# A change to a kernel

A Trainium2 kernel in Tile. Each change is traced through the code before it is run; then its result is given, and at the end why.

## The inputs

From the reference program:

~~~python
D_MODEL = 1024
BATCH = 1
SEQ = 128
DEPTH = 2
DEC_BATCH = 1
DEC_SEQ = 512
PAST_LEN = 128
GRID_W = 64
N_SSD_LAYERS = (DEPTH + 1) // 2
N_FNET_LAYERS = DEPTH // 2
SSD_HEAD_DIM = 64
SSD_HEADS = D_MODEL // SSD_HEAD_DIM
D_SSD = SSD_HEADS * SSD_HEAD_DIM
SSD_STATE = 128
SSD_GROUPS = 4
SSD_CONV = 5
SSD_CHUNK = 128
CONF_CH = D_MODEL
CONF_KERNEL = 31
FNET_GROUPS = 8
D_FF = ((8 * D_MODEL // 3 + 127) // 128) * 128
FFN_CONV = 3
N_MOD = 6
EPS = 1e-6
D_XBC = D_SSD + 2 * SSD_GROUPS * SSD_STATE
D_IN = D_SSD + D_XBC + 2 * SSD_HEADS + 2 * CONF_CH
DT_MIN = 1e-3
DT_MAX = 1e-1
kernel_name = "hybrid_ssd_conformer_fnet_prefix_step"
~~~

The reference program's inputs, by name, type and shape:

~~~text
x_prompt: float32 [1, 128, 1024]
x_sample: float32 [1, 512, 1024]
c: float32 [1, 1024]
state_ssd: float32 [1, 1, 2, 16, 64, 128]
c_ctx: float32 [1024]
w_mod: float32 [2, 1024, 6144]
b_mod: float32 [2, 6144]
g_mix: float32 [2, 1024]
g_ffn: float32 [2, 1024]
w_in: float32 [1, 1024, 5152]
ssd_conv_w: float32 [1, 5, 2048]
ssd_conv_b: float32 [1, 2048]
ssd_dt_bias: float32 [1, 2, 16]
ssd_a_log: float32 [1, 2, 16]
ssd_d: float32 [1, 16]
ssd_norm: float32 [1, 1024]
conf_conv_w: float32 [1, 31, 1024]
conf_conv_b: float32 [1, 1024]
conf_ln_g: float32 [1, 1024]
conf_ln_b: float32 [1, 1024]
w_out: float32 [1, 2048, 1024]
fnet_w: float32 [1, 1024, 1024]
fnet_b: float32 [1, 1024]
ffn_w_up: float32 [2, 1024, 5632]
ffn_conv_w: float32 [2, 3, 3, 5632]
ffn_w_down: float32 [2, 2816, 1024]
norm_f: float32 [1024]
~~~

## The kernel

This version passes the check below. Parts that the changes do not touch are left out, as marked.

~~~python
from contextlib import ExitStack
import numpy as np
import concourse.bass as bass
import concourse.tile as tile
from concourse import mybir
F32 = mybir.dt.float32
F32R = mybir.dt.float32r
I32 = mybir.dt.int32
AF = mybir.ActivationFunctionType
ALU = mybir.AluOpType
MULT, ADD, SUB, MIN, MAX = ALU.mult, ALU.add, ALU.subtract, ALU.min, ALU.max
P = 128
D = 1024
KD = D // P
NP_, NS = 128, 512
T = NP_ + NS
D_FF = 2816
NFF = D_FF // P
GRID_W = 64
ROWS = NS // GRID_W
EPS = 1e-6
CK = 31
LOW = 2000
DTAT = 1
ZMID = 0
CPAIRS = ((0,), (1, 2), (3, 4), (5, 6), (7,))
DTAT2 = 4
SCPE = (0,)
MODPE = {}
CROW = 12
VMODS = {}
YMODS = (1,) * 8
UMODS = (3, 3, 3, 3, 2, 2, 0, 0)
GPRE = {6: 9, 7: 14}
GPOST = {0: 15, 1: 15, 2: 16, 3: 16, 4: 17, 5: 17}
EPOOL = (0, 1)
LNY = {1: "mean", 3: "rstd"}
MRAW = 3
MODS0 = ({1: 2, 3: 2, 5: 2, 9: 2}, ((2,) * 8, (2,) * 8, (0,) * 8))
MODS1 = ({j: 1 for j in range(8)}, ((0,) * 8,) * 3)
MODSF = (1,) * 8
FB = 9
FIRST = (0, NFF, 1)
CHUNKS = ((6, 0), (7, 2), (5, 2), (4, 4))
ZFIRST = 0
ZLEAD = 1
PAD = CK // 2
UW = PAD + NP_ + PAD + NS
OW = UW - PAD
SB = NP_ + PAD
COLS = ((0, NP_, 0), (NP_, NS, 1))
BASE = 192
ALL = (0, 1, T)
SEGS = ((0, 1, 320), (320, 1, 320))
GAP = 2
TG = T + GAP
GAPPED = ((0, 1, 320), (320, 1, TG - 320))
RUNS = ((0, 3, P), (P, 2, P))
def size(s):
    return s[1] * s[2]
def flat(ap, s):
    return ap if s[1] == 1 else ap.rearrange("p (r w) -> p r w", w=s[2])
def tok(ap, s):
    t0, n, w = s
    return ap[:, t0:t0 + w] if n == 1 else ap[:, 0:T].rearrange("p (r w) -> p r w", w=w)[:, t0 // w::2, :]
def part(ps, s, off=0, sub=None):
    o = (512 if s[0] else 512 - size(s) if s != ALL else BASE) + off
    sub = sub or s
    return flat(ps[:, o:o + size(sub)], sub)
def pieces(s):
    t0, n, w = s
    if n > 1:
        return [((0, 1, w), 0, 0), ((2 * w, n - 1, w), w, 1)] if t0 == 0 else [(s, 0, 1)]
    out = []
    for c0, cn, j in COLS:
        lo, hi = max(t0, c0), min(t0 + w, c0 + cn)
        if lo < hi:
            out.append(((lo, 1, hi - lo), lo - t0, j))
    return out
_VEC = [
    ("g_mix", 2 * 8), ("g_ffn", 2 * 8), ("conf_ln_g", 8), ("ssd_norm", 8), ("norm_f", 8),
    ("b_mod", 2 * 48), ("ssd_conv_w", 5 * 16), ("ssd_conv_b", 16),
    ("conf_conv_w", CK * 8), ("conf_conv_b", 8), ("conf_ln_b", 8), ("fnet_b", 8),
]
NGAIN = 56
VOFF = {}
# ... lines 87 to 90 left out
NV = _o
def build(nc, A, O, dbg=None):
    with tile.TileContext(nc) as tc, ExitStack() as st:
        _body(nc, tc, st, A, O, dbg or {})
def _body(nc, tc, st, A, O, dbg):
    PS = bass.MemoryType.PSUM
    one = st.enter_context(tc.tile_pool(name="one", bufs=1))
    wp = st.enter_context(tc.tile_pool(name="wp", bufs=3))
    big = st.enter_context(tc.tile_pool(name="big", bufs=1))
    sm = st.enter_context(tc.tile_pool(name="sm", bufs=2))
    dr = st.enter_context(tc.tile_pool(name="dr", bufs=1, space=bass.MemoryType.DRAM))
    V, S, G, PE = nc.vector, nc.scalar, nc.gpsimd, nc.tensor
    def acc():
        return pools["acc"].tile([P, 1024], F32, tag="acc", name="acc")
    def misc():
        return pools["misc"].tile([P, 512], F32, tag="misc", name="misc") if "misc" in pools else acc()[:, 0:512]
    pools, open_ = {}, []
    def set_banks(accs, small):
        while open_:
            open_.pop().__exit__(None, None, None)
        pools.clear()
        for name, n in (("acc", accs), ("misc", small)):
            if n:
                open_.append(tc.tile_pool(name=f"{name}{accs}", bufs=n, space=PS))
                pools[name] = open_[-1].__enter__()
    set_banks(3, 2)
    cond = one.tile([P, KD, 2], F32, name="cond")
    S.dma_start(cond, A["cond"])
    vec = one.tile([P, NV], F32, name="vec")
    S.dma_start(vec, A["vec"])
    con = one.tile([P, 3 * P], F32, name="con")
# ... lines 122 to 124 left out
    V.tensor_scalar_mul(vec[:, 0:NGAIN], vec[:, 0:NGAIN], -0.5 / D)
    def vc(name, i):
        return vec[:, VOFF[name] + i:VOFF[name] + i + 1]
    def vs(name, i, n):
        return vec[:, VOFF[name] + i:VOFF[name] + i + n]
    ones = one.tile([P, P], F32, name="ones")
    V.memset(ones, 1.0)
    eps = one.tile([P, 1], F32, name="eps")
    V.memset(eps, EPS)
    def big_tile(dt, name, n=T):
        return big.tile([P, KD, TG], dt, tag="big", name=name, bufs=2)[:, :, 0:n]
    def x_tile(name):
        return big.tile([P, KD, T], F32, tag="bigx", name=name)
    def u_tile(dt, name):
        return big.tile([P, KD * UW + PAD], dt, tag="bigu", name=name)
    def mark(name):
        if "_mark" in dbg:
            dbg["_mark"](name, nc.get_next_instruction_name())
    def dump(name, ap):
        if name in dbg:
            nc.sync.dma_start(dbg[name], ap)
    def weights(src, m, k0=0, nk=KD):
        raw = wp.tile([P, nk, P], F32, tag="raw", name="raw", bufs=5)
        nc.sync.dma_start(raw, src[m][:, k0:k0 + nk, :])
        return split(raw)
    def split(raw, pool=wp, tags=("wh", "wl"), bufs=3):
        shape = list(raw.shape)
        wh = pool.tile(shape, F32R, tag=tags[0], name="wh", bufs=bufs)
        S.copy(wh, raw)
        wl = pool.tile(shape, F32R, tag=tags[1], name="wl", bufs=bufs)
        G.tensor_tensor(wl, raw, wh.bitcast(F32), op=SUB)
        return wh, wl
    def mtile_k(ps, w, act, k, n, segs=SEGS):
        (wh, wl), (ah, al) = w, act
        for p, (wt, at) in enumerate(((wh, ah), (wh, al), (wl, ah))):
            for s in segs:
                PE.matmul(part(ps, s), lhsT=wt[:, k, :], rhs=tok(at, s), start=(k == 0 and p == 0), stop=(k == n - 1 and p == 2))
    def mtile(ps, w, acts, segs=SEGS):
        for k, act in enumerate(acts):
            mtile_k(ps, w, act, k, len(acts), segs)
    def acts_of(h, l, ks=range(KD)):
        return [(h[:, k, :], l[:, k, :]) for k in ks]
    sc_ = one.tile([P, KD, 2], F32, name="sc_")
    S.activation(sc_, cond, AF.Silu)
    modc = [one.tile([P, 48, 2], F32, name=f"modc{l}") for l in range(2)]
    modA = [[one.tile([P, KD, 2], F32, name=f"A{l}{w}") for w in range(2)] for l in range(2)]
    def mod_tensor(pool, l, w):
        raw = pool.tile([P, KD, P], F32, tag="raw", name="mraw", bufs=MRAW if pool is not wp else 5)
        nc.sync.dma_start(raw, A["w_mod"][l][w])
        ps = misc()
        for k in range(KD):
            PE.matmul(ps[0:2, 0:P], lhsT=sc_[:, k, :], rhs=raw[:, k, :], start=(k == 0), stop=(k == KD - 1))
        mr = sm.tile([P, 384], F32, tag="sqt", name="mrow", bufs=3)[0:2, 0:P]
        S.copy(mr, ps[0:2, 0:P])
        def columns():
            pt = misc()
            PE.transpose(pt[:, 0:2], mr, ident[0:2, 0:2])
            V.tensor_scalar(modc[l][:, w, :], pt[:, 0:2], vc("b_mod", 48 * l + w), None, op0=ADD)
        return columns
    def cond_rows(pool, **kw):
        rows = [pool.tile([P, D], F32, name=f"crow{j}", **kw) for j in range(2)]
        for j in range(2):
            nc.sync.dma_start(rows[j], A["condr"][j:j + 1, :].broadcast_to([P, D]))
        return rows
    def mod_vector(raw, junk, crow, l, i):
        nc.sync.dma_start(raw, A["w_modT"][l][P * i:P * i + P, :])
        n = D // junk.shape[-1]
        m = sm.tile([P, 4], F32, tag="mm", name="mm")
        for j in range(2):
            for o in range(n):
                cs_ = slice(D // n * o, D // n * (o + 1))
                V.scalar_tensor_tensor(junk, in0=raw[:, cs_], scalar=1.0, in1=crow[j][:, cs_], op0=MULT, op1=MULT,
                                       accum_out=m[:, 2 * o + j:2 * o + j + 1])
        b = vc("b_mod", 48 * l + i)
        if n == 1:
            V.tensor_scalar(modc[l][:, i, :], m[:, 0:2], b, None, op0=ADD)
        else:
            V.scalar_tensor_tensor(modc[l][:, i, :], in0=m[:, 0:2], scalar=b, in1=m[:, 2:4], op0=ADD, op1=ADD)
    def mod_scale(l, which, gname, ks=slice(0, KD)):
        a = modA[l][which]
        k0, n = ks.start, ks.stop - ks.start
        V.scalar_tensor_tensor(a[:, ks, :], in0=modc[l][:, 24 * which + 8 + k0:24 * which + 8 + k0 + n, :], scalar=1.0,
                               in1=vs(gname, 8 * l + k0, n)[:, :, None].broadcast_to([P, n, 2]), op0=ADD, op1=MULT)
        return a
    def rsqrt_table(after):
        t = sm.tile([P, 1], F32, tag="gb", name="tab")
        S.activation(t, after, AF.Abs_reciprocal_sqrt, scale=0.0, bias=eps)
    def rstd(ps, out):
        n = out.shape[-1]
        y = sm.tile([P, 384], F32, tag="sqt", name="ry", bufs=3)[:, 0:n]
        S.activation(y, ps, AF.Abs_reciprocal_sqrt, scale=1.0 / D, bias=eps)
        V.tensor_tensor(out, y, y, op=MULT)
        V.scalar_tensor_tensor(out, in0=ps, scalar=D * EPS, in1=out, op0=ADD, op1=MULT)
        V.scalar_tensor_tensor(out, in0=out, scalar=-3.0 * D, in1=y, op0=ADD, op1=MULT)
    def square_tile(s):
        return flat(sm.tile([P, 384], F32, tag="sqt", name="sqt", bufs=3)[:, 0:size(s)], s)
    class SumSq:
        def __init__(self, bc=None):
            self.a = sm.tile([P, T], F32, tag="ssq", name="ssq", bufs=1)
            self.last = {}
            self.bc = bc or sm.tile([P, T], F32, tag="yss", name="bc", bufs=1)
        def add(self, x_ap, k, s):
            if k == 0:
                t = tok(self.a, s)
            else:
                t = square_tile(s)
            S.activation(t, tok(x_ap, s), AF.Square)
            if k == KD - 1:
                self.last[s] = t
            elif k:
                V.tensor_tensor(tok(self.a, s), tok(self.a, s), t, op=ADD)
        def finish(self, s, o):
            ps = misc()[:, 0:size(s)]
            for i, a in enumerate((tok(self.a, s), self.last[s])):
                PE.matmul(flat(ps, s), lhsT=ones, rhs=a, start=(i == 0), stop=(i == 1))
            bc = self.bc[:, o:o + size(s)]
            rstd(ps, bc)
            return bc
    def temp(name, n=T):
        return sm.tile([P, TG], F32, tag="hmt", name=name, bufs=2)[:, 0:n]
    def modulated(t, x, bc, a, k, s):
        for sub, o, j in pieces(s):
            V.scalar_tensor_tensor(tok(t, sub), in0=tok(x[:, k, :], sub), scalar=a[:, k, j:j + 1],
                                   in1=flat(bc[:, o:o + size(sub)], sub), op0=MULT, op1=MULT)
    def norm_split(x, bc, a, sh, k, xh, xl, s, gap=0):
        t = temp("hmt")
        modulated(t, x, bc, a, k, s)
        for sub, o, j in pieces(s):
            to = (sub[0] + j * gap, *sub[1:])
            S.activation(tok(xh[:, k, :], to), tok(t, sub), AF.Identity, bias=sh[:, k, j:j + 1])
            V.scalar_tensor_tensor(tok(xl[:, k, :], to), in0=tok(t, sub), scalar=sh[:, k, j:j + 1],
                                   in1=tok(xh[:, k, :], to).bitcast(F32), op0=ADD, op1=SUB)
    def residual(x, m, ps, gt, s):
        for sub, o, j in pieces(s):
            last = V.scalar_tensor_tensor(tok(x[:, m, :], sub), in0=part(ps, s, o, sub), scalar=gt[:, m, j:j + 1],
                                          in1=tok(x[:, m, :], sub), op0=MULT, op1=ADD)
        return last
    def product(src, k0, acts, segs, after, tiles=range(KD)):
        for m in tiles:
            ps = acc()
            mtile(ps, weights(src, m, k0, len(acts)), acts, segs)
            after(m, ps)
    def ffn_norm(l, x):
        a2, sh2 = modA[l][1], modc[l][:, 24:32, :]
        xh, xl = big_tile(F32R, "xh"), big_tile(F32R, "xl")
        def then(bc, s):
            mark(f"ffnorm{l}")
            if s[0] == 0:
                mod_scale(l, 1, "g_ffn")
            for k in range(KD):
                norm_split(x, bc, a2, sh2, k, xh, xl, s)
        return xh, xl, then
    def by_segment(src, k0, acts, x, gt, segs, then):
        ss = SumSq()
        for i, s in enumerate(segs):
            def after(m, ps):
                residual(x, m, ps, gt, s)
                ss.add(x[:, m, :], m, s)
                if m == 0:
                    rsqrt_table(x[:, m, s[0]:s[0] + 1])
            product(src, k0, acts, (s,), after)
            then(ss.finish(s, i * size(segs[0])), s)
    def transition(src, k0, acts, x, after, gt, then):
        n = len(acts) // 2
        product(src, k0, acts[:n], SEGS, after)
        by_segment(src, k0 + n, acts[n:], x, gt, SEGS, then)
# ... lines 291 to 294 left out
    zero = one.tile([P, KD * GAP], F32, name="zero")
# ... lines 296 to 300 left out
    with tc.tile_pool(name="sp", bufs=1) as sp:
        for k in range(0, KD, 2):
            nc.sync.dma_start(xin[:, k:k + 2, 0:T], A["xT"][:, k:k + 2, :])
        crow = cond_rows(sp)
        rsqrt_table(eps)
        junk = sp.tile([P, D], F32, name="junk0")
        ss = SumSq()
        for k in range(KD):
            for s in SEGS:
                ss.add(xin[:, k, :], k, s)
        bc0 = ss.bc
        for s in SEGS:
            ss.finish(s, s[0])
        for t in crow:
            S.activation(t, t, AF.Silu)
        def first_weights(src, m):
            raw = wp.tile([P, KD, src.shape[-1]], F32, tag="raw", name="raw", bufs=5)
            nc.sync.dma_start(raw, src[m])
            return split(raw, sp, (f"fh{m}", f"fl{m}"), 1)
        mods = {}
        def mod_start(k):
            if k < KD:
                mods[k] = [mod_tensor(sp, 0, w) for w in ((k, 8 + k) if k in SCPE else (k,))]
                if k not in SCPE:
                    raw = sp.tile([P, D], F32, tag="rawv", name="rawv", bufs=MRAW)
                    mod_vector(raw, junk, crow, 0, 8 + k)
        def norm_tile(k):
            if k < KD:
                for f in mods[k]:
                    f()
                mod_scale(0, 0, "g_mix", slice(k, k + 1))
                norm_split(xin, bc0, a1, sh, k, xh, xl, ALL, GAP)
# ... lines 333 to 341 left out
        pd, pg0, pa0 = (ps for ps, _ in first)
    dump("xh", xh.bitcast(F32)[:, :, 0:T])
    mx = tc.tile_pool(name="mx", bufs=1)
    mxp = mx.__enter__()
    def t640(name):
        return mxp.tile([P, TG], F32, tag="t640", name=name, bufs=5)
    def chunk(c):
        o = P * c + (GAP if c else 0)
        return slice(o, o + P)
    mark("dt")
    rows = mxp.tile([P, 80], F32, name="rows")
    S.dma_start(rows, A["rows"].broadcast_to([P, 80]))
    dtb, alog, dsk = rows[:, 0:32], rows[:, 32:64], rows[:, 64:80]
    def s160(name):
        return mxp.tile([P, 5, 32], F32, name=name)
    dtr = temp("dtr", TG)
    S.copy(dtr[0:32, :], pd[0:32, BASE:BASE + TG])
    dt, la, acs, eacs, dte, cdec = (s160(n) for n in ("dt", "la", "acs", "eacs", "dte", "cdec"))
    nega = mxp.tile([P, 32], F32, name="nega")
    acsd = dr.tile([2, 32, T], F32, name="acsd")
    def time_steps():
        mark("dt")
        pt = misc()
        for c in range(5):
# ... lines 366 to 373 left out
        S.activation(e_, e_, AF.Exp, scale=-1.0)
# ... lines 375 to 377 left out
        V.tensor_tensor(r_, e_, den, op=MULT)
        V.tensor_tensor(r2, r_, r_, op=MULT)
# ... lines 380 to 383 left out
        V.tensor_tensor(pol, pol, r_, op=MULT)
        V.scalar_tensor_tensor(dt, in0=x_, scalar=0.0, in1=pol, op0=MAX, op1=ADD)
        V.scalar_tensor_tensor(la, in0=dt, scalar=-1.0, in1=nega[:, None, :].broadcast_to([P, 5, 32]), op0=MULT, op1=MULT)
# ... lines 387 to 401 left out
        V.tensor_tensor(dte, dte, dt, op=MULT)
# ... lines 403 to 417 left out
    usum = sm.tile([P, T], F32, tag="ssq", name="usum", bufs=1)
    def long_conv(pair):
        o = {i: mxp.tile([P, OW], F32, tag="lc", name="lc", bufs=2) for i in pair}
# ... lines 421 to 424 left out
                    V.tensor_scalar(o[i], x, w, vc("conf_conv_b", i), op0=MULT, op1=ADD)
                else:
                    V.scalar_tensor_tensor(o[i], in0=x, scalar=w, in1=o[i], op0=MULT, op1=ADD)
        for b0, n, _ in COLS:
# ... lines 429 to 452 left out
    with tc.high_priority(offset=-LOW):
        for pair in CPAIRS:
            long_conv(pair)
            done = [i for p in CPAIRS[:CPAIRS.index(pair)] for i in p]
            for i in pair:
# ... lines 458 to 461 left out
                done.append(i)
    dump("u", u[:, :, 0:T])
    mark("x")
    yT = x_tile("yT")
    yss = sm.tile([P, T], F32, tag="yss", name="yss", bufs=1)
    def gate(k, out):
        ps = acc()
        mtile(ps, weights(w_in, k), acts, GAPPED)
        for c0, n, j in COLS:
            S.activation(out[:, c0:c0 + n], ps[:, BASE + j * GAP + c0:BASE + j * GAP + c0 + n], AF.Silu)
    def sum_squares(k):
        if k == 0:
            S.activation(yss, yT[:, k, :], AF.Square)
        else:
            for s in SEGS:
                t = square_tile(s)
                S.activation(t, tok(yT[:, k, :], s), AF.Square)
                G.tensor_tensor(tok(yss, s), tok(yss, s), t, op=ADD)
    def gate_after(k):
        t = t640("gz")
        gate(k, t)
        V.tensor_tensor(yT[:, k, :], yT[:, k, :], t[:, 0:T], op=MULT)
        sum_squares(k)
    def short_conv(m, name):
        ps = acc()
        mtile(ps, weights(w_in, KD + m), acts, GAPPED)
        a = t640("cv" + name)
        S.activation(a, ps[:, BASE:BASE + TG], AF.Identity, scale=vc("ssd_conv_w", 2 * 16 + m), bias=vc("ssd_conv_b", m))
        for j in (0, 1, 3, 4):
            d = j - 2
            lo, hi = max(0, -d), TG - max(0, d)
            V.scalar_tensor_tensor(a[:, lo:hi], in0=ps[:, BASE + lo + d:BASE + hi + d],
                                   scalar=vc("ssd_conv_w", j * 16 + m), in1=a[:, lo:hi], op0=MULT, op1=ADD)
        S.activation(a, a, AF.Silu)
        return a
    def bc4(ap):
        return ap[:, :, None].broadcast_to([P, ap.shape[1], 64])
    def heads(ap):
        return ap.rearrange("p (h w) -> p h w", w=64)
    def project(g, r):
        r["xs"], r["xb"] = [], []
        def x(h):
            r["xs"].append(short_conv(2 * g + h, f"x{h}"))
        def b():
            r["bt"] = short_conv(8 + g, "b")
        def c():
            r["ct"] = short_conv(12 + g, "c")
            for c in range(5):
                ps = misc()
                for i, s in enumerate(r["xs"] + [r["bt"]]):
                    PE.transpose(ps[:, P * i:P * i + P], s[:, chunk(c)], ident)
                t = mxp.tile([P, 384], F32, tag="xb", name="xb", bufs=8)
                S.copy(t, ps[:, 0:384])
                r["xb"].append(t)
        return [lambda: x(0), lambda: x(1), b, c]
    def col(t, g, c, d):
        return t[:, c, 8 * g + 4 * d:8 * g + 4 * d + 4]
    def state_step(r, g, d, c, h):
        xdd = mxp.tile([P, 256], F32, tag="xdd", name="xdd", bufs=2)
        G.tensor_tensor(heads(xdd), heads(r["xb"][c][:, 0:256]), bc4(col(dte, g, c, d)), op=MULT)
        ps = misc()
        PE.matmul(ps[:, 0:256], lhsT=r["xb"][c][:, 256:384], rhs=xdd, start=True, stop=True)
        hn = mxp.tile([P, 256], F32, tag=f"hst{d}", name="hn", bufs=(3, 4)[d])
        if h is None:
            S.copy(hn, ps[:, 0:256])
            nc.sync.dma_start(O["st"][d][:, 256 * g:256 * g + 256], hn)
        else:
            hd = mxp.tile([P, 256], F32, tag="hd", name="hd", bufs=1)
            G.tensor_tensor(heads(hd), heads(h), bc4(col(cdec, g, c, d)), op=MULT)
            V.tensor_tensor(hn, ps[:, 0:256], hd, op=ADD)
        return hn
    def states(r, g):
        for d in range(2):
            state_step(r, g, d, 0, None)
        h0 = []
        for d in range(2):
            t = mxp.tile([P, 256], F32, tag=f"hst{d}", name="h0", bufs=(3, 4)[d])
            S.dma_start(t, A["h0"][d][:, 256 * g:256 * g + 256])
            h0.append(t)
        r["hf"], r["hb"] = {1: h0[0]}, {4: h0[1]}
        for c in (4, 3, 2):
            r["hb"][c - 1] = state_step(r, g, 1, c, r["hb"][c])
    def scan_load(i):
        g, c = divmod(i, 5)
        Q[i]["e"] = []
        for d in range(2):
            pool, tag, n = (sm, "hmt", 2) if i % 3 == 2 else (mxp, "e", 4)
            e = pool.tile([P, 4, P], F32, tag=tag, name="e", bufs=n)
            EQ.dma_start(e, acsd[d:d + 1, 8 * g + 4 * d:8 * g + 4 * d + 4, P * c:P * c + P].broadcast_to([P, 4, P]))
            Q[i]["e"].append(e)
    def scan_a(r, g, c, q):
        cs_ = chunk(c)
        q["xd"] = []
        for d in range(2):
            e = q["e"][d]
            for h in range(4):
                i = 8 * g + 4 * d + h
                S.activation(e[:, h, :], e[:, h, :], AF.Relu, scale=-1.0, bias=acs[:, c, i:i + 1])
            S.activation(e, e, AF.Exp, scale=-1.0)
            x = mxp.tile([P, 256], F32, tag="xd", name="xd", bufs=3)
            G.tensor_tensor(heads(x), heads(r["xb"][c][:, 0:256]), bc4(col(dt, g, c, d)), op=MULT)
            q["xd"].append(x)
        y = mxp.tile([P, 256], F32, tag="y", name="y", bufs=3)
        G.tensor_tensor(heads(y), heads(r["xb"][c][:, 0:256]), bc4(dsk[:, 4 * g:4 * g + 4]), op=MULT)
        q["y"] = y
        if 0 < c < 4:
            r["hf"][c + 1] = state_step(r, g, 0, c, r["hf"][c])
        ps = misc()
        PE.matmul(ps[:, 0:P], lhsT=r["bt"][:, cs_], rhs=r["ct"][:, cs_], start=True, stop=True)
        cm = mxp.tile([P, 2, P], F32, tag="cm", name="cm", bufs=2)
        V.tensor_tensor(cm, ps[:, None, 0:P].broadcast_to([P, 2, P]), masks, op=MULT)
        q["cm"] = cm
    def scan_b(r, g, c, q):
        cs_ = chunk(c)
        for d in range(2):
            last = (G if d in EPOOL else V).tensor_tensor(q["e"][d], q["e"][d], q["cm"][:, d:d + 1, :].broadcast_to([P, 4, P]), op=MULT)
        ps = q["ps"] = misc()
        y = q["y"]
        for h in range(4):
            hs = slice(64 * h, 64 * h + 64)
            for d in range(2):
                PE.matmul(ps[:, P + 64 * h:P + 64 * h + 64], lhsT=q["e"][d][:, h, :], rhs=q["xd"][d][:, hs], start=(d == 0), stop=(d == 1))
        if c:
            po = misc()
            for d, hp in ((0, r["hf"][c]), (1, r["hb"][c])):
                PE.matmul(po[:, 256 * d:256 * d + 256], lhsT=r["ct"][:, cs_], rhs=hp, start=True, stop=True)
            t1 = q["t1"] = mxp.tile([P, 512], F32, tag="t1", name="t1", bufs=1)
            last = V.tensor_tensor(heads(t1), heads(po[:, 0:512]), bc4(eacs[:, c, 8 * g:8 * g + 8]), op=MULT)
            G.tensor_tensor(y, y, t1[:, 0:256], op=ADD)
            G.tensor_tensor(y, y, t1[:, 256:512], op=ADD)
    def scan_c(r, g, c, q):
        cs_ = slice(P * c, P * c + P)
        ps, y = q["ps"], q["y"]
        last = V.tensor_tensor(y, ps[:, P:P + 256], y, op=ADD)
        for h in range(2):
            PE.transpose(ps[:, 384 * h:384 * h + P], y[:, P * h:P * h + P], ident)
        for h in range(2):
            k = 2 * g + h
            if k in GPOST:
                S.copy(yT[:, k, cs_], ps[:, 384 * h:384 * h + P])
            else:
                last = V.tensor_tensor(yT[:, k, cs_], ps[:, 384 * h:384 * h + P], yT[:, k, cs_], op=MULT)
        if c == 4:
            for h in range(2):
                if 2 * g + h not in GPOST:
                    sum_squares(2 * g + h)
        return last
    mark("proj0")
    R = [{} for _ in range(4)]
    for f in project(0, R[0]):
        f()
    fillers = [[] for _ in range(20)]
    for k in range(KD):
        if k in GPOST:
            fillers[GPOST[k]].append(lambda k=k: gate_after(k))
        else:
            fillers[GPRE[k]].append(lambda k=k: gate(k, yT[:, k, :]))
    for g in range(1, 4):
        for n, f in enumerate(project(g, R[g])):
            fillers[5 * g - 5 + n].append(f)
    todo0 = list(range(16, 48))
    def mods(n):
        for f in [mod_tensor(wp, 0, todo0.pop(0)) for _ in range(n)]:
            f()
    L = {}
    def mod_rows():
        L["crow"] = cond_rows(wp, tag="raw", bufs=5)
        for t in L["crow"]:
            S.activation(t, t, AF.Silu)
    if VMODS:
        fillers[CROW].append(mod_rows)
    for i, n in MODPE.items():
        for _ in range(n // 2):
            fillers[i].append(lambda: mods(2))
    Q = [{} for _ in range(20)]
    EQ = nc.sync
    for i in range(-2, 21):
        mark(f"scan{i}")
        if i + 2 < 20:
            scan_load(i + 2)
        if 0 <= i + 1 < 20:
            g, c = divmod(i + 1, 5)
            if c == 0:
                states(R[g], g)
            scan_a(R[g], g, c, Q[i + 1])
        if 0 <= i < 20:
            mark(f"fill{i}")
            for f in fillers[i]:
                f()
            mark(f"scan{i}")
            g, c = divmod(i, 5)
            scan_b(R[g], g, c, Q[i])
        if 0 <= i - 1 < 20:
            g, c = divmod(i - 1, 5)
            ins = scan_c(R[g], g, c, Q[i - 1])
            with tc.issue_after(ins.ins):
                for _ in range(VMODS.get(i, 0)):
                    raw = wp.tile([P, D], F32, tag="raw", name="raw", bufs=5)
                    mod_vector(raw, t640("junk")[:, 0:512], L["crow"], 0, todo0.pop(0))
    dump("ytok", yT)
    mx.__exit__(None, None, None)
    set_banks(4, 0)
    yp_ = tc.tile_pool(name="yp", bufs=1)
    yp = yp_.__enter__()
    mark("y")
    for s in SEGS:
        ps = misc()[:, 0:size(s)]
        PE.matmul(ps, lhsT=ones, rhs=tok(yss, s), start=True, stop=True)
        rstd(ps, tok(yss, s))
    yh, yl = big_tile(F32R, "yh"), big_tile(F32R, "yl")
    for k in range(KD):
        V.scalar_tensor_tensor(yT[:, k, :], in0=yT[:, k, :], scalar=vc("ssd_norm", k), in1=yss, op0=MULT, op1=MULT)
        S.copy(yh[:, k, :], yT[:, k, :])
        G.tensor_tensor(yl[:, k, :], yT[:, k, :], yh[:, k, :].bitcast(F32), op=SUB)
    dump("yh", yh.bitcast(F32)[:, :, 0:T])
    x = x_tile("x")
    for k in range(KD):
        nc.sync.dma_start(x[:, k, :], A["xT"][:, k, :])
    gt = modc[0][:, 16:24, :]
    mm = yp.tile([P, 5, D], F32, name="mm0")
    for j in range(2):
        nc.sync.dma_start(mm[:, j, :], A["condr"][j:j + 1, :].broadcast_to([P, D]))
        S.activation(mm[:, j, :], mm[:, j, :], AF.Silu)
    def mods_y(n):
        for _ in range(min(n, len(todo0))):
            w = todo0.pop(0)
            mod_vector(mm[:, 3 + w % 2, :], mm[:, 2, :], [mm[:, j, :] for j in range(2)], 0, w)
    def ln_mean():
        mark("ln")
        ps = acc()
        for s in SEGS:
            for i, a in enumerate((usum, u[:, CPAIRS[-1][-1], :])):
                PE.matmul(part(ps, s), lhsT=ones, rhs=tok(a, s), start=(i == 0), stop=(i == 1))
        mu = temp("mu")
        S.mul(mu, ps[:, BASE:BASE + T], 1.0 / D)
        ss = L["ss"] = SumSq()
        for i in range(KD):
            V.tensor_tensor(u[:, i, :], u[:, i, :], mu, op=SUB)
            for s in SEGS:
                ss.add(u[:, i, :], i, s)
    def ln_rstd():
        mark("ln")
        for s in SEGS:
            L["ss"].finish(s, s[0])
        L["h"], L["l"] = (yp.tile([P, KD, T], F32R, name=n) for n in ("uh", "ul"))
        for i in range(KD):
            t = u[:, i, :]
            V.tensor_tensor(t, t, L["ss"].bc, op=MULT)
            S.activation(t, t, AF.Silu, scale=vc("conf_ln_g", i), bias=vc("conf_ln_b", i))
            S.copy(L["h"][:, i, :], t)
            G.tensor_tensor(L["l"][:, i, :], t, L["h"][:, i, :].bitcast(F32), op=SUB)
    mark("wout")
    def after_w(m, ps):
        with tc.issue_after(residual(x, m, ps, gt, ALL).ins):
            mods_y(UMODS[m])
    def after_y(m, ps):
        mods_y(YMODS[m])
        residual(x, m, ps, gt, ALL)
        f = LNY.get(m)
        if f:
            (ln_mean if f == "mean" else ln_rstd)()
            mark("wout")
    product(A["w_out"], 0, acts_of(yh, yl), SEGS, after_y)
    xh, xl, then = ffn_norm(0, x)
    transition(A["w_out"], KD, acts_of(L["h"], L["l"]), x, after_w, gt, then)
    dump("x1", x[:, :, 0:T])
    yp_.__exit__(None, None, None)
    def ffn(l, x, xh, xl, mods, segs, then):
        mark(f"ffn{l}")
        background = big_background()
        mods_up, mods_down = mods
        acts = acts_of(xh, xl)
        wup, wdn = A["ffn_w_up"][l], A["ffn_w_down"][l]
        gt = modc[l][:, 40:48, :]
        with tc.tile_pool(name=f"ff{l}", bufs=1) as fp:
            cw = fp.tile([P, 9 * 44], F32, name="cw")
            S.dma_start(cw, A["ffn_conv_w"][l])
            def conv(ps, m):
                a = fp.tile([P, T], F32, tag="cv", name="cva", bufs=4)
                def w(r, c):
                    i = (3 * r + c) * 44 + m
                    return cw[:, i:i + 1]
# ... lines 744 to 762 left out
            def first_up():
                w = [weights(wup, b) for b in FIRST]
                ps0.update((b, acc()) for b in FIRST)
                for k in range(KD):
                    for b, w_ in zip(FIRST, w):
                        mtile_k(ps0[b], w_, acts[k], k, KD, SEGS[:1])
                for b, w_ in zip(FIRST, w):
                    mtile(ps0[b], w_, acts, SEGS[1:])
            def up(j):
# ... lines 772 to 781 left out
                h_ = fp.tile([P, T], F32R, tag="fh", name="fh", bufs=FB)
                l_ = fp.tile([P, T], F32R, tag="fl", name="fl", bufs=FB)
# ... lines 784 to 787 left out
            def after(n, m, ps):
                background(residual(x, m, ps, gt, ALL), mods_down[n][m])
# ... lines 790 to 802 left out
    class Background:
        def __init__(self, rows, junk, raws):
            self.crow, self.junk, self.raws, self.n = rows, junk, raws, 0
            for j in range(2):
                nc.sync.dma_start(rows[j], A["condr"][j:j + 1, :].broadcast_to([P, D]))
                S.activation(rows[j], rows[j], AF.Silu)
        def __call__(self, ins, n):
            with tc.issue_after(ins.ins):
                for l, i in [todo.pop(0) for _ in range(min(n, len(todo)))]:
                    mod_vector(self.raws(), self.junk, self.crow, l, i)
    def big_background():
        mm = u_tile(F32, "mm")[:, 0:5 * D].rearrange("p (i d) -> p i d", d=D)
        n = iter(range(100))
        return Background([mm[:, j, :] for j in range(2)], mm[:, 2, :], lambda: mm[:, 3 + next(n) % 2, :])
    A3, sh1, gt1 = modA[1][0], modc[1][:, 0:8, :], modc[1][:, 16:24, :]
    H = NS // 2
    F = {}
    sh2x = one.tile([P, KD], F32, name="sh2x")
    def fourier_norm(bc, s):
# ... lines 822 to 828 left out
        for k in range(KD):
# ... lines 830 to 836 left out
            f = sm.tile([P, 384], F32, tag="sqt", name="f", bufs=3)[:, 0:2 * P].rearrange("p (s t) -> p s t", s=2)
# ... lines 838 to 843 left out
    ffn(0, x, xh, xl, MODS0, RUNS, fourier_norm)
    dump("x2", x[:, :, 0:T])
    mark("fnorm")
    with tc.tile_pool(name="fn", bufs=1) as fn:
        def table(name, n):
            th, tl = (fn.tile([P, n], F32R, name=name + v) for v in "hl")
            for o in range(0, n, 1024):
                cs_ = slice(o, min(n, o + 1024))
                raw = wp.tile([P, cs_.stop - o], F32, tag="raw", name=name, bufs=5)
                S.dma_start(raw, A[name][:, cs_])
                S.copy(th[:, cs_], raw)
                G.tensor_tensor(tl[:, cs_], raw, th[:, cs_].bitcast(F32), op=SUB)
            return th, tl
        d1h, d1l = table("dft1", 256)
        dsh, dsl = table("dfts", 2048)
        dp = fn.tile([P, 256], F32, name="dp")
        S.dma_start(dp, A["dftp"])
        xh, xl = F["h"], F["l"]
        mark("dft")
        junk = fn.tile([P, 512], F32, name="junk")
        background = Background([fn.tile([P, D], F32, name=f"fcrow{j}") for j in range(2)], junk, lambda: wp.tile([P, D], F32, tag="raw", name="raw", bufs=5))
        gb = fn.tile([P, KD, 2], F32, name="gb")
        V.tensor_tensor(gb, gt1, vs("fnet_b", 0, KD)[:, :, None].broadcast_to([P, KD, 2]), op=MULT)
        vp = fn.tile([P, KD, 256], F32, name="vp")
        for g in range(KD):
            ps = misc()[:, 0:256]
            for p, (at, tt) in enumerate(((xh, d1h), (xl, d1h), (xh, d1l))):
                PE.matmul(ps, lhsT=at[:, g, 0:P], rhs=tt, start=(p == 0), stop=(p == 2))
            S.copy(vp[:, g, :], ps)
        fh = u_tile(F32R, "fh")[:, 0:KD * T].rearrange("p (k t) -> p k t", t=T)
        fl = fn.tile([P, KD, T], F32R, name="fl")
        tv = [t.rearrange("p (o t s k) -> p o t s k", o=2, t=2, s=2) for t in (dsh, dsl)]
        B = [{} for _ in range(KD)]
        def channels(g, half):
# ... lines 878 to 884 left out
            if not half:
                vh = B[g]["h"] = wp.tile([P, 4, 256], F32R, tag="wh", name="vh", bufs=3)
                vl = B[g]["l"] = wp.tile([P, 4, 256], F32R, tag="wl", name="vl", bufs=3)
# ... lines 888 to 922 left out
        def after(m, ps):
            background(residual(x, m, ps, gt1, ALL), MODSF[m])
            for c0, cn, j in COLS:
                S.activation(x[:, m, c0:c0 + cn], x[:, m, c0:c0 + cn], AF.Identity, bias=gb[:, m, j:j + 1])
        transition(A["fnet_w"], 0, acts_of(fh, fl), x, after, gt1, then)
    dump("x3", x[:, :, 0:T])
    def final(bc, s):
        mark("final")
        for k in range(KD):
            V.scalar_tensor_tensor(tok(x[:, k, :], s), in0=tok(x[:, k, :], s), scalar=vc("norm_f", k), in1=bc, op0=MULT, op1=MULT)
            nc.sync.dma_start(O["yT"][:, k, s[0]:s[0] + s[2]], tok(x[:, k, :], s))
# ... lines 934 to 936 left out
def _cols(a):
    a = np.asarray(a)
    r = a.reshape(-1, a.shape[-1] // P, P)
    return r.transpose(2, 0, 1).reshape(P, -1)
def _tiles(w):
    *n, r, c = w.shape
    w = w.reshape(*n, r // P, P, c // P, P)
    return np.moveaxis(w, (-2, -3, -4), (-4, -3, -2))
def _tables():
    i = np.arange(P)
    up = (i[:, None] <= i[None, :]).astype(np.float64)
    consts = np.concatenate([np.eye(P), up, up.T], 1)
    def cs(n, rows, cols, sign, norm):
        ang = 2 * np.pi * (np.outer(rows, cols) % n) / n
        return np.cos(ang) * norm, sign * np.sin(ang) * norm
    dft1 = np.concatenate(cs(P, i, i, 1, 1.0), 1)
    dftp = np.concatenate(cs(NP_, i, i, -1, 1 / np.sqrt(NP_ * P)), 1)
    l = np.arange(NS // 2)
    both = [np.stack(cs(NS, l, 2 * l + o, -1, 1 / np.sqrt(NS * P))) for o in range(2)]
    dfts = np.stack(both).reshape(2, 2, 2, P, NS // 2).transpose(3, 0, 2, 1, 4).reshape(P, -1)
    return {k: np.ascontiguousarray(v, dtype=np.float32) for k, v in
            (("consts", consts), ("dft1", dft1), ("dftp", dftp), ("dfts", dfts))}
def host_arrays(inputs):
    a = {k: np.asarray(v) for k, v in inputs.items()}
    x = np.concatenate([a["x_prompt"][0], a["x_sample"][0]], 0)
    out = {
        "xT": x.reshape(T, KD, P).transpose(2, 1, 0),
        "cond": np.stack([a["c_ctx"].reshape(KD, P), a["c"].reshape(KD, P)], 0).transpose(2, 1, 0),
        "h0": a["state_ssd"].reshape(2, D, P).transpose(0, 2, 1),
        "vec": np.concatenate([_cols(a[n]) for n, _ in _VEC], 1),
    }
    order = lambda t: t.reshape(2, 4, 4).transpose(1, 0, 2).reshape(32)
    out["rows"] = np.concatenate([order(a["ssd_dt_bias"][0]), order(a["ssd_a_log"][0]), a["ssd_d"][0]])[None, :]
    out["condr"] = np.concatenate([a["c_ctx"].reshape(1, D), a["c"].reshape(1, D)], 0)
    out["w_mod"] = _tiles(a["w_mod"])
    out["w_modT"] = a["w_mod"].transpose(0, 2, 1)
    out["ffn_conv_w"] = np.stack([_cols(t) for t in a["ffn_conv_w"]])
    w = a["w_in"][0]
    out["w_in"] = _tiles(np.concatenate([w[:, :3 * D], w[:, 3 * D + 32:]], 1))
    out["w_dt"] = w[:, 3 * D:3 * D + 32].reshape(1, KD, P, 32).transpose(0, 2, 1, 3)
    out["w_out"], out["fnet_w"] = _tiles(a["w_out"][0]), _tiles(a["fnet_w"][0])
    out["ffn_w_up"], out["ffn_w_down"] = _tiles(a["ffn_w_up"]), _tiles(a["ffn_w_down"])
    out.update(_tables())
    return {k: np.ascontiguousarray(v) for k, v in out.items()}
def kernel(**inputs):
# ... lines 982 to 985 left out
    A = {k: nc.dram_tensor("in_" + k, v.shape, F32, kind="ExternalInput").ap() for k, v in arrays.items()}
    O = {"yT": nc.dram_tensor("yT", (P, KD, T), F32, kind="ExternalOutput").ap(),
         "st": nc.dram_tensor("st", (2, P, D), F32, kind="ExternalOutput").ap()}
# ... lines 989 to 994 left out
~~~

## The check

Each version is built for the chip and then run in the instruction-level simulator with its race detector on. The run must end, and the outputs must be finite and agree with the reference within bounds. A version can fail by a data race, a semaphore race, a deadlock, NaN or inf, wrong values, a read of memory that it has not written, or a refusal by the build. The simulator fills memory that was never written with NaN and refuses most reads of bytes that still belong to an earlier tile. Tile gives a tile its slot at its first write; tiles of one tag take their slots in the order in which the code first writes them, while other ready work may be reordered; a deadlock over slots is found when the kernel is built.

## Change 1, to the kernel above

~~~diff
--- before.py
+++ after.py
@@ -26,15 +26,14 @@
 CPAIRS = ((0,), (1, 2), (3, 4), (5, 6), (7,))
 DTAT2 = 4
 SCPE = (0,)
-MODPE = {}
-CROW = 12
-VMODS = {}
-YMODS = (1,) * 8
-UMODS = (3, 3, 3, 3, 2, 2, 0, 0)
+MODPE = {18: 4, 19: 4}
+YFILL = {19: 1, 20: 2, 21: 2}
+YMODS = (0,) * 5 + (1,) * 11
+UMODS = (2, 2, 1, 0, 0, 0, 0, 0)
 GPRE = {6: 9, 7: 14}
 GPOST = {0: 15, 1: 15, 2: 16, 3: 16, 4: 17, 5: 17}
-EPOOL = (0, 1)
-LNY = {1: "mean", 3: "rstd"}
+EPOOL = ()
+LNY = {5: "mean", 8: "rstd"}
 MRAW = 3
 MODS0 = ({1: 2, 3: 2, 5: 2, 9: 2}, ((2,) * 8, (2,) * 8, (0,) * 8))
 MODS1 = ({j: 1 for j in range(8)}, ((0,) * 8,) * 3)
@@ -55,6 +54,7 @@
 GAP = 2
 TG = T + GAP
 GAPPED = ((0, 1, 320), (320, 1, TG - 320))
+CHUNKED = ((0, 1, 3 * P), (3 * P, 1, 2 * P))
 RUNS = ((0, 3, P), (P, 2, P))
 def size(s):
     return s[1] * s[2]
@@ -64,7 +64,7 @@
     t0, n, w = s
     return ap[:, t0:t0 + w] if n == 1 else ap[:, 0:T].rearrange("p (r w) -> p r w", w=w)[:, t0 // w::2, :]
 def part(ps, s, off=0, sub=None):
-    o = (512 if s[0] else 512 - size(s) if s != ALL else BASE) + off
+    o = (0 if ps.shape[-1] == 512 else 512 if s[0] else 512 - size(s) if s != ALL else BASE) + off
     sub = sub or s
     return flat(ps[:, o:o + size(sub)], sub)
 def pieces(s):
@@ -80,7 +80,7 @@
 _VEC = [
     ("g_mix", 2 * 8), ("g_ffn", 2 * 8), ("conf_ln_g", 8), ("ssd_norm", 8), ("norm_f", 8),
     ("b_mod", 2 * 48), ("ssd_conv_w", 5 * 16), ("ssd_conv_b", 16),
-    ("conf_conv_w", CK * 8), ("conf_conv_b", 8), ("conf_ln_b", 8), ("fnet_b", 8),
+    ("conf_conv_w", CK * 8), ("conf_conv_b", 8), ("conf_ln_b", 8), ("fnet_b", 8), ("ssd_d", 8),
 ]
 NGAIN = 56
 VOFF = {}
@@ -349,9 +349,9 @@
         o = P * c + (GAP if c else 0)
         return slice(o, o + P)
     mark("dt")
-    rows = mxp.tile([P, 80], F32, name="rows")
-    S.dma_start(rows, A["rows"].broadcast_to([P, 80]))
-    dtb, alog, dsk = rows[:, 0:32], rows[:, 32:64], rows[:, 64:80]
+    rows = mxp.tile([P, 64], F32, name="rows")
+    S.dma_start(rows, A["rows"].broadcast_to([P, 64]))
+    dtb, alog = rows[:, 0:32], rows[:, 32:64]
     def s160(name):
         return mxp.tile([P, 5, 32], F32, name=name)
     dtr = temp("dtr", TG)
@@ -561,9 +561,6 @@
             x = mxp.tile([P, 256], F32, tag="xd", name="xd", bufs=3)
             G.tensor_tensor(heads(x), heads(r["xb"][c][:, 0:256]), bc4(col(dt, g, c, d)), op=MULT)
             q["xd"].append(x)
-        y = mxp.tile([P, 256], F32, tag="y", name="y", bufs=3)
-        G.tensor_tensor(heads(y), heads(r["xb"][c][:, 0:256]), bc4(dsk[:, 4 * g:4 * g + 4]), op=MULT)
-        q["y"] = y
         if 0 < c < 4:
             r["hf"][c + 1] = state_step(r, g, 0, c, r["hf"][c])
         ps = misc()
@@ -576,7 +573,6 @@
         for d in range(2):
             last = (G if d in EPOOL else V).tensor_tensor(q["e"][d], q["e"][d], q["cm"][:, d:d + 1, :].broadcast_to([P, 4, P]), op=MULT)
         ps = q["ps"] = misc()
-        y = q["y"]
         for h in range(4):
             hs = slice(64 * h, 64 * h + 64)
             for d in range(2):
@@ -587,30 +583,34 @@
                 PE.matmul(po[:, 256 * d:256 * d + 256], lhsT=r["ct"][:, cs_], rhs=hp, start=True, stop=True)
             t1 = q["t1"] = mxp.tile([P, 512], F32, tag="t1", name="t1", bufs=1)
             last = V.tensor_tensor(heads(t1), heads(po[:, 0:512]), bc4(eacs[:, c, 8 * g:8 * g + 8]), op=MULT)
-            G.tensor_tensor(y, y, t1[:, 0:256], op=ADD)
-            G.tensor_tensor(y, y, t1[:, 256:512], op=ADD)
+            q["y"] = mxp.tile([P, 256], F32, tag="y", name="y", bufs=3)
+            G.tensor_tensor(q["y"], t1[:, 0:256], t1[:, 256:512], op=ADD)
     def scan_c(r, g, c, q):
         cs_ = slice(P * c, P * c + P)
-        ps, y = q["ps"], q["y"]
-        last = V.tensor_tensor(y, ps[:, P:P + 256], y, op=ADD)
+        ps = q["ps"]
+        if c:
+            y = q["y"]
+            V.tensor_tensor(y, ps[:, P:P + 256], y, op=ADD)
+        else:
+            y = mxp.tile([P, 256], F32, tag="y", name="y", bufs=3)
+            S.copy(y, ps[:, P:P + 256])
         for h in range(2):
             PE.transpose(ps[:, 384 * h:384 * h + P], y[:, P * h:P * h + P], ident)
         for h in range(2):
             k = 2 * g + h
+            yk, ps_ = yT[:, k, cs_], ps[:, 384 * h:384 * h + P]
             if k in GPOST:
-                S.copy(yT[:, k, cs_], ps[:, 384 * h:384 * h + P])
+                out = yk
             else:
-                last = V.tensor_tensor(yT[:, k, cs_], ps[:, 384 * h:384 * h + P], yT[:, k, cs_], op=MULT)
-        if c == 4:
-            for h in range(2):
-                if 2 * g + h not in GPOST:
-                    sum_squares(2 * g + h)
-        return last
+                out = mxp.tile([P, 256], F32, tag="y", name="yc", bufs=3)[:, 0:P]
+            V.scalar_tensor_tensor(out, in0=r["xs"][h][:, chunk(c)], scalar=vc("ssd_d", k), in1=ps_, op0=MULT, op1=ADD)
+            if k not in GPOST:
+                V.tensor_tensor(yk, out, yk, op=MULT)
     mark("proj0")
     R = [{} for _ in range(4)]
     for f in project(0, R[0]):
         f()
-    fillers = [[] for _ in range(20)]
+    fillers = [[] for _ in range(22)]
     for k in range(KD):
         if k in GPOST:
             fillers[GPOST[k]].append(lambda k=k: gate_after(k))
@@ -623,16 +623,43 @@
     def mods(n):
         for f in [mod_tensor(wp, 0, todo0.pop(0)) for _ in range(n)]:
             f()
-    L = {}
-    def mod_rows():
-        L["crow"] = cond_rows(wp, tag="raw", bufs=5)
-        for t in L["crow"]:
-            S.activation(t, t, AF.Silu)
-    if VMODS:
-        fillers[CROW].append(mod_rows)
     for i, n in MODPE.items():
         for _ in range(n // 2):
             fillers[i].append(lambda: mods(2))
+    Y = {}
+    x = yT
+    gt = modc[0][:, 16:24, :]
+    def y_segment(s):
+        mark("y")
+        if s[0] == 0:
+            Y["h"], Y["l"] = big_tile(F32R, "yh"), big_tile(F32R, "yl")
+        ps = misc()[:, 0:size(s)]
+        PE.matmul(ps, lhsT=ones, rhs=tok(yss, s), start=True, stop=False)
+        for k in (6, 7):
+            t = square_tile(s)
+            S.activation(t, tok(yT[:, k, :], s), AF.Square)
+            PE.matmul(ps, lhsT=ones, rhs=t, start=False, stop=(k == 7))
+        bc = tok(yss, s)
+        rstd(ps, bc)
+        for k in range(KD):
+            y, yh, yl = (tok(t[:, k, :], s) for t in (yT, Y["h"], Y["l"]))
+            V.scalar_tensor_tensor(y, in0=y, scalar=vc("ssd_norm", k), in1=bc, op0=MULT, op1=MULT)
+            S.copy(yh, y)
+            G.tensor_tensor(yl, y, yh.bitcast(F32), op=SUB)
+        for k in range(KD):
+            nc.sync.dma_start(tok(x[:, k, :], s), tok(A["xT"][:, k, :], s))
+    ytodo = [(s, m) for s in CHUNKED for m in range(KD)]
+    def y_product():
+        mark("wout")
+        s, m = ytodo.pop(0)
+        ps = misc()
+        mtile(ps, weights(A["w_out"], m), acts_of(Y["h"], Y["l"]), (s,))
+        return residual(x, m, ps, gt, s)
+    def y_fill(n):
+        for _ in range(n):
+            y_product()
+    for i, n in YFILL.items():
+        fillers[i].append(lambda n=n: y_fill(n))
     Q = [{} for _ in range(20)]
     EQ = nc.sync
     for i in range(-2, 21):
@@ -644,40 +671,22 @@
             if c == 0:
                 states(R[g], g)
             scan_a(R[g], g, c, Q[i + 1])
-        if 0 <= i < 20:
+        if 0 <= i < 22:
             mark(f"fill{i}")
             for f in fillers[i]:
                 f()
             mark(f"scan{i}")
+        if 0 <= i < 20:
             g, c = divmod(i, 5)
             scan_b(R[g], g, c, Q[i])
         if 0 <= i - 1 < 20:
             g, c = divmod(i - 1, 5)
-            ins = scan_c(R[g], g, c, Q[i - 1])
-            with tc.issue_after(ins.ins):
-                for _ in range(VMODS.get(i, 0)):
-                    raw = wp.tile([P, D], F32, tag="raw", name="raw", bufs=5)
-                    mod_vector(raw, t640("junk")[:, 0:512], L["crow"], 0, todo0.pop(0))
-    dump("ytok", yT)
+            scan_c(R[g], g, c, Q[i - 1])
+            if g == 3 and c in (2, 4):
+                y_segment(CHUNKED[c == 4])
     mx.__exit__(None, None, None)
-    set_banks(4, 0)
     yp_ = tc.tile_pool(name="yp", bufs=1)
     yp = yp_.__enter__()
-    mark("y")
-    for s in SEGS:
-        ps = misc()[:, 0:size(s)]
-        PE.matmul(ps, lhsT=ones, rhs=tok(yss, s), start=True, stop=True)
-        rstd(ps, tok(yss, s))
-    yh, yl = big_tile(F32R, "yh"), big_tile(F32R, "yl")
-    for k in range(KD):
-        V.scalar_tensor_tensor(yT[:, k, :], in0=yT[:, k, :], scalar=vc("ssd_norm", k), in1=yss, op0=MULT, op1=MULT)
-        S.copy(yh[:, k, :], yT[:, k, :])
-        G.tensor_tensor(yl[:, k, :], yT[:, k, :], yh[:, k, :].bitcast(F32), op=SUB)
-    dump("yh", yh.bitcast(F32)[:, :, 0:T])
-    x = x_tile("x")
-    for k in range(KD):
-        nc.sync.dma_start(x[:, k, :], A["xT"][:, k, :])
-    gt = modc[0][:, 16:24, :]
     mm = yp.tile([P, 5, D], F32, name="mm0")
     for j in range(2):
         nc.sync.dma_start(mm[:, j, :], A["condr"][j:j + 1, :].broadcast_to([P, D]))
@@ -686,6 +695,7 @@
         for _ in range(min(n, len(todo0))):
             w = todo0.pop(0)
             mod_vector(mm[:, 3 + w % 2, :], mm[:, 2, :], [mm[:, j, :] for j in range(2)], 0, w)
+    L = {}
     def ln_mean():
         mark("ln")
         ps = acc()
@@ -694,7 +704,7 @@
                 PE.matmul(part(ps, s), lhsT=ones, rhs=tok(a, s), start=(i == 0), stop=(i == 1))
         mu = temp("mu")
         S.mul(mu, ps[:, BASE:BASE + T], 1.0 / D)
-        ss = L["ss"] = SumSq()
+        ss = L["ss"] = SumSq(temp("lnbc"))
         for i in range(KD):
             V.tensor_tensor(u[:, i, :], u[:, i, :], mu, op=SUB)
             for s in SEGS:
@@ -714,14 +724,15 @@
     def after_w(m, ps):
         with tc.issue_after(residual(x, m, ps, gt, ALL).ins):
             mods_y(UMODS[m])
-    def after_y(m, ps):
-        mods_y(YMODS[m])
-        residual(x, m, ps, gt, ALL)
-        f = LNY.get(m)
+    while ytodo:
+        n = 2 * KD - len(ytodo)
+        with tc.issue_after(y_product().ins):
+            mods_y(YMODS[n])
+        f = LNY.get(n)
         if f:
             (ln_mean if f == "mean" else ln_rstd)()
-            mark("wout")
-    product(A["w_out"], 0, acts_of(yh, yl), SEGS, after_y)
+    mark("wout")
+    set_banks(4, 0)
     xh, xl, then = ffn_norm(0, x)
     transition(A["w_out"], KD, acts_of(L["h"], L["l"]), x, after_w, gt, then)
     dump("x1", x[:, :, 0:T])
@@ -958,6 +969,7 @@
             (("consts", consts), ("dft1", dft1), ("dftp", dftp), ("dfts", dfts))}
 def host_arrays(inputs):
     a = {k: np.asarray(v) for k, v in inputs.items()}
+    a["ssd_d"] = np.repeat(a["ssd_d"], 64, axis=-1)
     x = np.concatenate([a["x_prompt"][0], a["x_sample"][0]], 0)
     out = {
         "xT": x.reshape(T, KD, P).transpose(2, 1, 0),
@@ -966,7 +978,7 @@
         "vec": np.concatenate([_cols(a[n]) for n, _ in _VEC], 1),
     }
     order = lambda t: t.reshape(2, 4, 4).transpose(1, 0, 2).reshape(32)
-    out["rows"] = np.concatenate([order(a["ssd_dt_bias"][0]), order(a["ssd_a_log"][0]), a["ssd_d"][0]])[None, :]
+    out["rows"] = np.concatenate([order(a["ssd_dt_bias"][0]), order(a["ssd_a_log"][0])])[None, :]
     out["condr"] = np.concatenate([a["c_ctx"].reshape(1, D), a["c"].reshape(1, D)], 0)
     out["w_mod"] = _tiles(a["w_mod"])
     out["w_modT"] = a["w_mod"].transpose(0, 2, 1)
~~~

### Trace

1. Hunks in order.
- Constants: `MODPE` and `YFILL` fill iterations 18 to 21, `EPOOL = ()` moves the mask multiplies to Vector, and `YMODS`, `UMODS` and `LNY` are rescheduled.
- `CHUNKED` splits 384 and 256 tokens; `part` returns offset 0 for a 512-wide tile.
- `_VEC` gains `ssd_d`; `rows` shrinks to 64.
- `scan_a` and `scan_b` drop the skip term; tag "y" is first written in `scan_b` or `scan_c`.
- `scan_c` adds the skip from `r["xs"][h][:, chunk(c)]`, a tile of tag "t640".
- `fillers` grows to 22; new `y_segment` and `y_product` use misc banks, tag "big", `yss`, and `x = yT`.
- The block after the scan is removed; `set_banks(4, 0)` moves later; `SumSq(temp("lnbc"))` uses tag "hmt".
- Host: `ssd_d` is repeated by 64, and `rows` loses its tail.

2. Does `ssd_d` carry the same values? `np.repeat(a["ssd_d"], 64, axis=-1)` makes 16 entries into 1024, and `_cols` gives 8 columns. Column k, partition p is head 2k + p//64. The old code used `dsk[:, 4g+h]` for channels 256g+64h, which is the same head. The gains remain the first 16+16+8+8+8 = 56 columns, since the new entry stands last. The values agree.

3. Do `part` and `residual` address a misc tile correctly? For s = (0,1,384), `pieces` gives (0,1,128) at offset 0 and (128,1,256) at offset 128. With width 512 the base is 0, so reads are 0:128 and 128:384. The matmuls write 0:384. For (384,1,256) there is one piece, 0:256. Both lie in one 2 KiB bank.

4. Are the gate columns written before `y_product` reads them? Fillers 18 and 19 each call `mods(2)` twice, giving w = 16 to 19 and then 20 to 23. `YFILL` lambdas are appended after them. The first product, in filler 19, reads `modc[0][:, 16:24]` at m = 0, which is w = 16. Filler 21 never runs because `range(-2, 21)` stops at 20; `while ytodo` takes the remaining 13 products, n = 3 to 15. Those add 11 modulation vectors and `UMODS` adds 5, so 16 to 39 are written, as before.

5. Is `yT` safe to become `x` by parts? `y_segment(CHUNKED[0])` runs after `scan_c` of chunk 2 in group 3, iteration 18. Gates for k = 0..5 end in filler 17, and 6 and 7 were gated in fillers 9 and 14. The DMA into columns 0:384 follows reads that Tile tracks. Later `scan_c` calls touch columns 384:640 only. The squares of 6 and 7 are added by the new PE accumulation into one misc tile: start on the `yss` matmul, stop at k = 7. This closes.

6. The longer life of `xs`. The slots: `mxp.tile([P, TG], F32, tag="t640", name=name, bufs=5)`, unchanged. `project(g)` writes four of them in order: x0, x1, b, c. Formerly the x tiles ended with the transposes inside `c()`. Now `scalar_tensor_tensor(out, in0=r["xs"][h][:, chunk(c)], ...)` reads them until `scan_c(g, 4)`. For g = 0 this is iteration 5 (i - 1 = 4).
Slot count by hand:
- before the loop: x0(0), x1(0), bt(0), ct(0), four slots;
- filler 0: x0(1), the fifth slot;
- filler 1: x1(1), no slot free.
In the old version x0(0) and x1(0) were free here, so x1(1) and bt(1) fitted, and ct(1) took the slot of bt(0).

7. Can x1(1) be served by a release that does not need later work? bt(0) is last read by the `lhsT=r["bt"][:, cs_]` matmul in `scan_a(0, 4)`, run at iteration 3 before filler 3. Its misc tile comes before those of filler 3. So other ready work may reach it while x1(1) waits, and x1(1) can take that slot. The acc tiles do not forbid it: x1(1), bt(1) and ct(1) can hold at most the three acc slots.

8. Can bt(1) then be served? Remaining holders:
- ct(0), read in `scan_b(0, 4)` at iteration 4, by `lhsT=r["ct"][:, cs_]`;
- x0(0) and x1(0), read in `scan_c(0, 4)` at iteration 5;
- x0(1) and x1(1), read by the transposes in `c()` of filler 3 and by later scans.
`scan_b(0, 4)` needs `ps = q["ps"] = misc()` and `po = misc()`. Tag "misc" has two slots (`set_banks(3, 2)`), and its tiles are first written in code order. Filler 3 comes earlier, and there `c()` writes five misc tiles, each holding transposes over `r["xs"] + [r["bt"]]`. The first two can start with x0(1) and x1(1), but their third transpose reads bt(1), which is not written. They hold both misc slots. The third tile cannot start, and `scan_b(0, 3)` and `scan_b(0, 4)` stand behind it.

9. Is the ring closed? bt(1) waits for a t640 slot. The ct(0) slot waits for `scan_b(0, 4)`, and the x slots wait for `scan_c(0, 4)`, which reads the `ps` of the same `scan_b`. `scan_b(0, 4)` waits for misc slots behind the five tiles of `c()`. Those wait for bt(1). If only the oldest slot could be reused, x1(1) would already wait on x0(0), and the ring would be shorter. No ordering of other ready work breaks either ring, because data use, slot count and first-write order fix its links. The `tc.high_priority(offset=-LOW)` around `long_conv` adds none of these slots. The ring is a deadlock at iteration 3.

10. Tag "y", three slots. `scan_c` at c = 0 writes y and then up to two `yc` tiles, while y of c = 1 exists already from `scan_b`. At i = 16: y(1) is written by `scan_b`, then y(0), then yc for h = 0, three slots. The yc of h = 1 needs a release: y(0) is done after both transposes, and yc(h=0) after its multiply, neither depending on it. For g = 0, k = 0 and 1 lie in `GPOST`, so only g = 3 uses yc. No ring here.

11. Remaining places. `xs` is SBUF and `ps_` is the only PSUM tensor input of the Vector instruction, which the Trainium skill's PSUM page permits (at most one). `t1` is still consumed by Pool from SBUF. In the tail, `mu` and `lnbc` use the two "hmt" slots, and `mu` is last read before `ffn_norm` asks for a temp. `big` tiles yh and yl replace xh and xl only after filler 17. The left-out parts of `long_conv` and `time_steps` do not enter the ring.

12. Weighing. Values, PSUM offsets, modulation order and operand legality close on the lines quoted. The new read of `r["xs"]` in `scan_c` keeps four of five t640 slots held while `project(1)` wants four more, and the transposes of `c()` block both misc slots. It depends on no timing, so it ranks first. The forecast is a slot deadlock found when the kernel is built.

Verdict before the run: it deadlocks (chance of passing: 4 in 100).

### Result

The version deadlocked.

~~~text
DeadlockException: Deadlock detected!
Tile mm_6225 (needed by I-6226, InstDMACopy from kernel.py::818) is waiting for a slot of tag 'bigu' of pool 'big' (bufs=1); all of that tag's slots are held by u_608.
Tile e_2579 (needed by I-2580, InstDMACopy from kernel.py::550) is waiting for a slot of tag 'e' (without tag= or offset=, a tile's tag is its name) of pool 'mx' (bufs=4); all of that tag's slots are held by e_2211, e_2213, e_2327, e_2329.
Tile xd_2458 (needed by I-2459, InstTensorTensor from kernel.py::562) is waiting for a slot of tag 'xd' (without tag= or offset=, a tile's tag is its name) of pool 'mx' (bufs=3); all of that tag's slots are held by xd_2336, xd_2343, xd_2451.
Tile e_2774 (needed by I-2775, InstDMACopy from kernel.py::550) is waiting for a slot of tag 'hmt' of pool 'sm' (bufs=2); all of that tag's slots are held by e_2442, e_2444.
Tile cvb_2412 (needed by I-2413, InstActivation from kernel.py::489) is waiting for a slot of tag 't640' of pool 'mx' (bufs=5); all of that tag's slots are held by cvc_2003, cvx0_1817, cvx0_2193, cvx1_1879, cvx1_2296.
Tile misc_2550 (needed by I-2551, InstMatmult from kernel.py::512) is waiting for a slot of tag 'misc' (without tag= or offset=, a tile's tag is its name) of pool 'misc2' (bufs=4); all of that tag's slots are held by misc_2526, misc_2532, misc_2538, misc_2544.
Tile acc_2696 (needed by I-2703, InstMatmult from kernel.py::161) is waiting for a slot of tag 'acc' (without tag= or offset=, a tile's tag is its name) of pool 'acc2' (bufs=2); all of that tag's slots are held by acc_2357, acc_2464.
Tile wh_3030 (needed by I-3031, InstTensorCopy from kernel.py::153) is waiting for a slot of tag 'wh' (without tag= or offset=, a tile's tag is its name) of pool 'wp' (bufs=3); all of that tag's slots are held by wh_2699, wh_2807, wh_2923.
[cut]
~~~

## Trying a fix

Step 9 found this ring: `cvb_2412` lacks a `t640` slot because `scan_c` keeps `cvx0_1817` and `cvx1_1879`. Correction: `misc2` has four slots; `misc_2550`, the fifth transpose tile, waits. The message is cut. For `GPOST` channels, `yT` can hold the skip early, freeing both.

~~~diff
--- before.py
+++ after.py
@@ -502,5 +502,10 @@
         r["xs"], r["xb"] = [], []
         def x(h):
-            r["xs"].append(short_conv(2 * g + h, f"x{h}"))
+            k = 2 * g + h
+            a = short_conv(k, f"x{h}")
+            r["xs"].append(a)
+            if k in GPOST:
+                for c0, n, j in COLS:
+                    V.tensor_scalar(yT[:, k, c0:c0 + n], a[:, j * GAP + c0:j * GAP + c0 + n], vc("ssd_d", k), None, op0=MULT)
         def b():
             r["bt"] = short_conv(8 + g, "b")
@@ -601,9 +606,8 @@
             yk, ps_ = yT[:, k, cs_], ps[:, 384 * h:384 * h + P]
             if k in GPOST:
-                out = yk
+                V.tensor_tensor(yk, ps_, yk, op=ADD)
             else:
                 out = mxp.tile([P, 256], F32, tag="y", name="yc", bufs=3)[:, 0:P]
-            V.scalar_tensor_tensor(out, in0=r["xs"][h][:, chunk(c)], scalar=vc("ssd_d", k), in1=ps_, op0=MULT, op1=ADD)
-            if k not in GPOST:
+                V.scalar_tensor_tensor(out, in0=r["xs"][h][:, chunk(c)], scalar=vc("ssd_d", k), in1=ps_, op0=MULT, op1=ADD)
                 V.tensor_tensor(yk, out, yk, op=MULT)
     mark("proj0")
~~~

For groups 0 to 2 the x tiles end in `project` again, so their `t640` slots return before the next `bt`. Group 3 keeps two x tiles, `bt` and `ct`, leaving one slot for successive `gz` tiles. No SBUF is added. `yT` is now written from `project(0)` on, before any `scan_c` or `gate_after` for those channels. The main risk is a second fault in the tail that the deadlock hid. Chance of passing: 80 in 100.

The patched version passed the check.

The run confirms that the build no longer deadlocks and that the outputs agree with the reference; the patched version was not run on a chip. The patch cures the fault. It gives up part of the change: for the six `GPOST` channels the skip term is again computed ahead of `scan_c`, now in `project`, with two extra Vector multiplies per tile. Channels 6 and 7 keep the late read.

## Why change 1 failed

The rule that decides the case is this: tiles of one tag are first written in code order, and a slot comes back only after its tile's last use. Before the change the transposes in `c()` were the last readers of the x tiles, so `project(1)` found their `t640` slots free without waiting for any later `scan_b` or `scan_c`.

On a chip. The build stops while the instructions are being ordered, so no program exists and nothing reaches a chip.

The trace in hindsight. Steps 6, 8 and 9 decided it, and the ring is the real cause.

Step 7, "at most the three acc slots", is false: pool `acc2` has bufs=2.

Step 8, "Tag "misc" has two slots", is false: pool `misc2` has bufs=4. So "They hold both misc slots" should be four held, and "The third tile cannot start" should be the fifth. Step 12 repeats "both misc slots". Both counts came from `set_banks(3, 2)`; a later bank change, likely `set_banks(2, 4)`, is on left-out lines. The ring survives because `c()` writes five tiles.

The result settles step 7: bt of group 0 holds no slot, and x1 of group 1 holds one. The shorter ring that step 9 offers conditionally is not the one met. Step 12's "keeps four of five t640 slots held" credits the new read with too much: that read keeps only the two x tiles, and at the deadlock group 0 holds three slots, `cvc_2003`, `cvx0_1817` and `cvx1_1879`.

The patched version bears out step 10: group 3 still uses `yc` with three "y" slots, and no ring appeared there.

To carry over. When a change adds a late reader of a tile from a rotating tag, recount that tag's live tiles at each later first write, then check whether the step that would release a slot itself waits on the blocked tile, through data, through slots of this or another tag, or through first-write order. Take slot counts from the pools in force there, not from the first `set_banks` call.
